# A change to a kernel

A Trainium2 kernel in raw Bass. Each change is traced through the code before it is run; then its result is given, and at the end why.

## The inputs

From the reference program:

~~~python
D_MODEL = 1024
BATCH = 1
SEQ = 256
DEPTH = 1
RW_HEAD_DIM = 64
RW_WIDTH = D_MODEL // 2
RW_HEADS = RW_WIDTH // RW_HEAD_DIM
RW_DECAY_RANK = 64
RW_ICLR_RANK = 64
RW_GATE_RANK = 128
RW_GN_EPS = 64e-5
RET_QK_DIM = 64
RET_QK_WIDTH = D_MODEL // 2
RET_HEADS = RET_QK_WIDTH // RET_QK_DIM
RET_V_DIM = 2 * RET_QK_DIM
RET_V_WIDTH = RET_HEADS * RET_V_DIM
RET_CHUNK = 128
ROPE_BASE = 10000.0
RET_GN_EPS = 1e-5
D_FF = 2816
CONV_WIDTH = 3
RMS_EPS = 1e-6
RW_SIZES = (RW_WIDTH, RW_WIDTH, RW_WIDTH, RW_DECAY_RANK, RW_ICLR_RANK, RW_GATE_RANK)
RET_SIZES = (RET_QK_WIDTH, RET_QK_WIDTH, RET_V_WIDTH, RET_V_WIDTH)
RW_COLS = sum(RW_SIZES)
RET_COLS = sum(RET_SIZES)
IN_SIZES = (RW_COLS, RET_COLS, D_MODEL, D_MODEL)
IN_COLS = sum(IN_SIZES)
DEPTH_2 = 2
N_A_LAYERS = DEPTH_2 // 2
N_B_LAYERS = DEPTH_2 - N_A_LAYERS
SSM_EXPAND = 2
D_INNER = SSM_EXPAND * D_MODEL
SSM_HEAD_DIM = 64
SSM_HEADS = D_INNER // SSM_HEAD_DIM
SSM_GROUPS = 4
SSM_HPG = SSM_HEADS // SSM_GROUPS
def setup_inputs(seed=0):
    out = dict(first_inputs(seed))
    for name, value in second_inputs(seed + 1).items():
        if name != "x":
            out[name + "_2"] = value
    return out
def setup_inputs(seed=0):
    import zlib
    import numpy as np
    out = dict(_drawn_inputs(seed))
    spreads = {}
    factors = {'rw_w2': 8.0,
     'rw_lnx_b': 8.0,
     'ffn_conv_b': 6.115,
     'ssm_conv_b_2': 3.968,
     'kv_norm_w_2': 8.0,
     'k_norm_w_2': 8.0,
     'attn_norm_w_2': 8.0,
     'q_norm_w_2': 8.0,
     'attn_sinks_2': 34.393,
     'ple_norm_w_2': 8.0}
    for name, (base, spread) in spreads.items():
        noise = np.random.default_rng([zlib.crc32(name.encode()), seed]).standard_normal(out[name].shape)
        drawn = base * np.exp(spread * noise) if base else spread * noise
        out[name] = jnp.asarray(drawn.astype(out[name].dtype))
    for name, factor in factors.items():
        out[name] = (out[name] * factor).astype(out[name].dtype)
    return out
~~~

## The kernel

This version passes the check below. Parts that the changes do not touch are left out, as marked.

~~~python
from contextlib import ExitStack
import numpy as np
import concourse.bass as bass
from concourse import mybir
F32 = mybir.dt.float32
F32R = mybir.dt.float32r
I32 = mybir.dt.int32
ALU = mybir.AluOpType
ACT = mybir.ActivationFunctionType
AX = mybir.AxisListType
P = 128
D = 1024
KT = D // P
T = 256
# ... lines 15 to 17 left out
def constants():
# ... lines 19 to 30 left out
    parts["off0L"] = parts["off0"].T
    causal = np.where(col <= row, 0.0, NEG)
    before = np.where(col > row, 0.0, NEG)
# ... lines 34 to 45 left out
RW = (6, 2, 3, 0, 1, 4, 5)
def weight_units():
# ... lines 48 to 57 left out
    for j in RW:
        out.append((f"rw{j}", "w_in", 0, KT, 256 * j, 256))
# ... lines 60 to 115 left out
def build(nc, io, out, where, ncols):
    ctx = ExitStack()
    with ctx:
# ... lines 119 to 132 left out
        lora = sb("lora", [P, 2, 512])
# ... lines 134 to 137 left out
        xT = (sb("xT_upper", [P, KT, T], F32R), sb("xT_lower", [P, KT, T], F32R))
# ... lines 139 to 173 left out
        cc, gT = ar(11280, 4, 256), ar(12304, 4, 256)
# ... lines 175 to 182 left out
        lor = ar(22032, 2, 256)
        inv, invT, t1, lk = ar(23056, 8, P), ar(24080, 8, P), ar(25104, 8, P), ar(11280, 8, P)
        mid = ar(25616, 8)
        yrw = ar(16400, 4, T)
        yrwT = two(15376, 12304, 4, T)
        vr, gr = h, ar(2048, 2, D)
        sg = ar(21520, 2, 2, D)
        qT, kTr = ar(6672, 4, T), ar(7696, 4, T)
        sT = ar(25104, 8, P)
        rst = ar(11280, 4, T)
        orow = ar(13328, 2, D)
        oT = two(17424, 4096, KT, T)
        ro = lora
        mrow, mT = ar(13328, 2, D), two(9232, 11280, KT, T)
        mtmp = ar(19472, 512)
        actT = two(2048, 7680, 22, T)
        acc = ar(13312, 2, 4, T)
        zrow = ar(2048, 2, 2048)
        xbc = ar(6144, 24, T)
        cbm = postw[:, :].rearrange("p (a b) -> p a b", a=2)
        xs = ar(12288, 2, 2048)
        cacc = ar(22528, 4, T)
# ... lines 205 to 210 left out
        ygT = [two(6144 + 2048 * b, 7168 + 2048 * b, 4, T) for b in range(2)]
        prow, pT = ar(2048, 2, T), two(2560, 3072, 2, T)
        psg = ar(3584, 2, 512)
        xT2 = two(20480, 22528, KT, T)
# ... lines 215 to 218 left out
        aqT = ar(15360, 2, 4, T)
        akT = ar(17408, 2, T)
        akr = ar(17920, 2, T)
# ... lines 222 to 224 left out
        aoT = two(9216, 11264, KT, T)
# ... lines 226 to 311 left out
        def _(pe):
# ... lines 313 to 343 left out
            def turned(name, keys, banks, norm=None):
                w = unit(name)
                for c in range(2):
                    ps = take(pe, keys[c], banks[c])
                    for k in range(KT):
                        if norm is not None and c == 0 and k % 4 == 0:
                            xT_ready(norm, 2 + k // 2)
                        last = mm3(ps[:, 0:T], both(w, every, k, slice(c * P, c * P + P)), both(xT, every, k, every),
# ... lines 352 to 364 left out
                                       both(w, every, t % 2, slice(512 * f, 512 * f + 512)), t == 0, t == n - 1)
                            if t == n - 1:
                                fill(last, (key, i, f))
                    if t == n - 1:
                        used(f"{name}{t // 2}", key=(key, 1, 1))
                    elif t % 2:
                        used(f"{name}{t // 2}", last)
            def rows_half(name, half, ps, keys, x, ready=None):
                w = unit(f"{name}.{half}")
                for i in range(2):
                    if ready:
                        ready(2 * half + i + 1)
                    for k in range(4):
                        last = mm3(ps[i][:, :], both(x, every, 4 * half + k, slice(i * P, i * P + P)),
                                   both(w, every, k, every), half + k == 0, half == 1 and k == 3)
                    if half:
                        fill(last, keys[i])
                used(f"{name}.{half}", *((last,) if half == 0 else (None, keys[1])))
            def rows(name, keys, banks, x, ready=None):
                ps = [take(pe, keys[i], banks[i]) for i in range(2)]
                for half in range(2):
                    rows_half(name, half, ps, keys, x, ready)
            def xT_ready(n, pieces):
                pe.wait_ge(sem("xT_lower_ready"), 4 * n + pieces)
            def column_turns(g):
                pe.wait_ge(sem(f"stage_landed{g}"), 16 * len(STAGES[g]))
                n = sum(p[2] for p in STAGES[g])
                turns(("cols", g), 4 + g % 4 if g else 0, [stage[0:n, g, :]])
            pe.wait_ge(sem("ident_landed"), 16)
            column_turns(0)
            norm_turns(0)
            dense_banks = {}
            def dense(place):
                for m in range(*quarters[place]):
                    name, (half, r) = DENSE[m // 8], divmod(m % 8, 4)
                    i, kk = divmod(r, 2)
                    key = lambda t: (name, t)
                    if half == kk == 0:
                        dense_banks[i] = take(pe, key(i), 6 + i)
                    w = unit(f"{name}.{half}")
                    for k in (2 * kk, 2 * kk + 1):
                        last = mm3(dense_banks[i][:, :], both(xT, every, 4 * half + k, slice(i * P, i * P + P)),
                                   both(w, every, k, every), half + k == 0, half == 1 and k == 3)
                    if half and kk:
                        fill(last, key(i))
                    if i and kk:
                        used(f"{name}.{half}", *((last,) if half == 0 else (None, key(1))))
            def lora_product(name, p, bank, a, b):
                ps = take(pe, (name, p), bank)
                fill(mm(ps[:, 0:T], a, b, start=True, stop=True), (name, p))
            for m, j in enumerate(RW):
                turned(f"rw{j}", [("rw", 2 * j), ("rw", 2 * j + 1)], (2 * (m % 2), 2 * (m % 2) + 1),
                       0 if m == 0 else None)
                if m == 0:
                    column_turns(1)
                if m == 1:
                    column_turns(2)
                    column_turns(3)
                if m == 2:
                    column_turns(4)
                    pe.wait_ge(sem("lora_landed"), 48)
                    pe.wait_ge(sem("lora_in"), 2)
                    for p in range(4):
                        c = slice(P * p, P * p + P)
                        lora_product("w", p, 4 + p % 2, lora[0:64, 0, c], lor[0:64, 0, :])
                        lora_product("a", p, 6 + p % 2, lora[64:128, 0, c], pr[64:128, 12, 1:257])
                if m == 3:
                    pe.wait_ge(sem("consts_landed"), 16)
                    pe.wait_ge(sem("kk_squared"), 4)
                    ps = take(pe, ("ss",), 6)
                    for i in range(2):
                        for p in range(4):
# ... lines 437 to 444 stand in the diff
                        ps = take(pe, ("kn", q), 4 + q)
                        for e in range(2):
                            p = 2 * q + e
                            for i in range(2):
                                last = mm(ps[:, T * e + P * i:T * e + P * i + P],
                                          kwide[:, i, P * p:P * p + P], ident, start=True, stop=True)
                        fill(last, ("kn", q))
            dense("bonus")
            pe.wait_ge(sem("rk_ready"), 4)
            for q in range(2):
                ps = take(pe, ("bs", q), 4 + q)
                for e in range(2):
                    last = mm(ps[:, T * e:T * e + T], const("blk"), ex2[:, 2 * q + e, :], start=True, stop=True)
                fill(last, ("bs", q))
            dense("values")
            pe.wait_ge(sem("shifted"), 14)
            for i in range(2):
                turns(("vT", i), 2 + i, [pr[:, 8 + p, 1 + P * i:1 + P * i + P] for p in range(4)])
            dense("decayed")
            pe.wait_ge(sem("decayed"), 1)
            for n in range(2):
                if n == 0:
                    turns(("kbT", 0), 2, [kt[:, p, 0, :] for p in range(4)])
                    turns(("kbT", 1), 3, [bt[:, p, 0, :] for p in range(4)])
                for hd in range(8):
                    p, o = hd // 2, hd % 2
                    r = slice(64 * o, 64 * o + 64)
                    ps = take(pe, ("m", n, hd), hd % 4)
                    mm(ps[:, 0:256], bt[r, p, n, :], zr[r, p, n, :], start=True, stop=True)
                    fill(mm(ps[:, 256:512], kt[r, p, n, :], zr[r, p, n, :], start=True, stop=True), ("m", n, hd))
                for o in range(2):
                    r = slice(64 * o, 64 * o + 64)
                    ps = take(pe, ("L", n, o), 4 + o)
                    for p in range(4):
                        last = mm(ps[:, P * p:P * p + P], zr[r, p, n, 0:P], bt[r, p, n, :], start=True, stop=True)
                    fill(last, ("L", n, o))
                dense(("L", n))
                pe.wait_ge(sem("inv_start"), n + 1)
                for k in range(1, LEVELS):
                    for q in range(2):
                        pe.wait_ge(sem("lk_ready"), 12 * n + 2 * (k - 1) + q + 1)
                        if k > 1:
                            emptied(pe, ("x", n, k - 1, q), ("xt", n, k - 1, q))
                        ps = take(pe, ("t1", n, k, q), 4 + q)
                        for e in range(4):
                            last = mm(ps[:, P * e:P * e + P], lk[:, 4 * q + e, :], inv[:, 4 * q + e, :],
                                      start=True, stop=True)
                        fill(last, ("t1", n, k, q))
                    dense(("t", n, k))
                    for q in range(2):
                        emptied(pe, ("t1", n, k, q))
                        for key, a, b, bank in ((("x", n, k, q), invT, t1, 2 * q), (("xt", n, k, q), t1, invT, 2 * q + 1)):
                            if key[0] == "x" and k == LEVELS - 1:
                                continue
                            ps = take(pe, key, bank)
                            for e in range(4):
                                hd = 4 * q + e
                                last = mm(ps[:, P * e:P * e + P], a[:, hd, :], b[:, hd, :], start=True, stop=True)
                            fill(last, key)
                    dense(("x", n, k))
                if n:
                    pe.wait_ge(sem("qk_rope"), 2)
                    for i in range(2):
                        turns(("qT", i), 2 * i, [qr[:, i, P * p:P * p + P] for p in range(4)])
                    for i in range(2):
                        turns(("kTr", i), 2 * i + 1, [kr[:, i, P * p:P * p + P] for p in range(4)])
                emptied(pe, ("vT", 0), ("vT", 1))
                if n:
                    pe.wait_ge(sem("state_ready"), 1)
                ps = take(pe, ("rhs", n), 4)
                for p in range(4):
                    if n:
# ... lines 517 to 682 left out
            def group_turns(g, i):
                pe.wait_ge(sem("yg_rows"), 2 * g + i + 1)
                turns(("gT", g, i), 7, [xs[:, i, 512 * g + P * j:512 * g + P * j + P] for j in range(4)])
# ... lines 686 to 868 left out
        def _(pool):
# ... lines 870 to 883 left out
            pool.dma_start(lora[0:64, 0, :], io["rw_w2"][0]).then_inc(sem("lora_landed"), 16)
            pool.dma_start(lora[64:128, 0, :], io["rw_a2"][0]).then_inc(sem("lora_landed"), 16)
            pool.dma_start(lora[:, 1, :], io["rw_g2"][0]).then_inc(sem("lora_landed"), 16)
# ... lines 887 to 895 left out
            for n in range(2):
                for k in range(1, LEVELS):
                    if k == 1:
                        pool.wait_ge(sem("mats_ready"), 8 * (n + 1))
                    for q in range(2):
                        if k > 1:
                            full(pool, ("t1", n, k - 1, q))
                        elif n:
                            full(pool, ("t1", 0, LEVELS - 1, q))
                        pool.tensor_tensor(lk[:, 4 * q:4 * q + 4, :], mats[:, 4 * q:4 * q + 4, 0, :],
                                           const(f"off{k}").unsqueeze(1).broadcast_to([P, 4, P]), ALU.mult) \
                            .then_inc(sem("lk_ready"), 1)
            full(pool, ("o", 1, 0))
            full(pool, ("o", 1, 1))
            pool.dma_start(h[:, :, :], io["x"].rearrange("o (i p) d -> p (o i) d", p=P)).then_inc(sem("x_again"), 16)
            pool.wait_ge(sem("h_ready"), 2)
            spread_row(postw[:, :], io["norm_ffn_post"][0], "postw_landed")
            for m in range(2):
                pool.wait_ge(sem("h_ready" if m else "yz_ready"), 8)
                pool.dma_start(prow[:, :, :], io["p_2"][m].rearrange("o (i p) c -> p (o i) c", p=P)) \
                    .then_inc(sem("p_landed"), 16)
        @block.scalar
        def _(act):
            chain = [0]
            def link(ins):
                chain[0] += 1
                ins.then_inc(sem("act_chain"), 1)
                act.wait_ge(sem("act_chain"), chain[0])
            A = act.activation
            split_at = [0]
            def split_to(name, more=0):
                while split_at[0] <= min(index[name] + more + PARTS - 2, len(units) - 1):
                    n = split_at[0]
                    act.wait_ge(unit_landed[n % LOADS], 16 * (n // LOADS + 1))
                    part_free(act, n)
                    A(part(upper, PARTS, n), part(loaded, LOADS, n), ACT.Copy).then_inc(uppers, 1)
                    split_at[0] += 1
            def upper_of(dst, key, k0, i, n=4):
                ps = full(act, key)
                A(dst[0][:, k0:k0 + n, P * i:P * i + P], ps[:, :].rearrange("p (a b) -> p a b", a=n), ACT.Copy) \
                    .then_inc(sem("operand_uppers"), 1)
            def norm_upper(n):
                for x in ((xT2, xT) if n == 4 else (xT,)):
                    for q in range(2):
                        for i in range(2):
                            xs_count[0] += 1
                            act.wait_ge(sem("xT_scaled"), xs_count[0])
                            A(x[0][:, 4 * q:4 * q + 4, P * i:P * i + P],
                              hs[:, i, 512 * q:512 * q + 512].rearrange("p (a b) -> p a b", a=4), ACT.Copy) \
                                .then_inc(sem("xT_upper_ready"), 1)
            xs_count = [0]
            def norm(n):
                for i in range(2):
                    if n == 0:
                        act.wait_ge(sem(f"x_landed{i}"), 16)
                    else:
                        act.wait_ge(sem("h_ready"), 2 * n + i - 1)
                    A(hs[:, i, :], h[:, i, :], ACT.Square, accum_out=ssq[:, i:i + 1]).then_inc(sem("sq_done"), 1)
                    act.wait_ge(sem("sq_done"), 2 * n + i + 1)
                    act.wait_ge(sem("eps_set"), 1)
                    A(rstd[:, i:i + 1], ssq[:, i:i + 1], ACT.Sqrt, scale=1.0 / D, bias=eps6).then_inc(sem("root"), 1)
            def post_norm(key, count):
                for i in range(2):
                    for f in range(2):
                        ps = full(act, (key, i, f))
                        A(hs[:, i, 512 * f:512 * f + 512], ps[:, :], ACT.Square,
                          accum_out=ssq[:, 2 * i + f:2 * i + f + 1]).then_inc(sem("post_sq"), 1)
                act.wait_ge(sem("post_sum"), count)
                A(rstd[:, 0:2], ssq[:, 0:2], ACT.Sqrt, scale=1.0 / D, bias=eps6).then_inc(sem("root2"), 1)
            def copy(dst, key, w=512, func=ACT.Copy):
                ps = full(act, key)
                empty(A(dst, ps[:, 0:w], func), key)
# ... lines 968 to 974 stand in the diff
            def dense(place):
                before, after = quarters[place]
                until = max(before, after - 3)
                for m in range(dense_at[0] + 1, until + 1):
                    name, r = DENSE[(m - 1) // 8], (m - 1) % 8 + 1
                    if r in (6, 8):
                        dense_out(name, 0 if r == 6 else 1)
                    if r in (4, 8):
                        split_to(f"{name}.{r // 4 - 1}", 2)
                dense_at[0] = max(dense_at[0], until)
            def dense_out(name, i):
                if name in ("rq", "rk"):
                    copy((qr if name == "rq" else kr)[:, i, :], (name, i))
                elif name[1] == "v":
                    f = int(name[2])
                    copy(vr[:, i, 512 * f:512 * f + 512], (name, i))
                elif name[1] == "g":
                    f = int(name[2])
                    copy(gr[:, i, 512 * f:512 * f + 512], (name, i), func=ACT.Silu)
                else:
                    f = int(name[2])
                    copy(sg[:, i, f // 2, 512 * (f % 2):512 * (f % 2) + 512], (name, i), func=ACT.Sigmoid)
            act.wait_ge(sem("keep_ready"), 1)
            for m, j in enumerate(RW):
                for c in (2 * j, 2 * j + 1):
                    ps = full(act, ("rw", c))
                    A(pr[:, c, 1:257], ps[:, 0:T], ACT.Identity, scale=keep[:, c:c + 1]).then_inc(sem("rw_kept"), 1)
                split_to(f"rw{j}", 2)
                if m == 1:
                    act.wait_ge(sem("shifted"), 2)
                    A(lor[:, 1, :], pr[:, 13, 1:257], ACT.Sigmoid).then_inc(sem("lora_in"), 1)
                    A(lor[0:64, 0, :], pr[0:64, 12, 1:257], ACT.Tanh).then_inc(sem("lora_in"), 1)
                if m == 2:
                    for p in range(4):
                        act.wait_ge(sem("shifted"), 3 + p)
                        A(ex[:, p, :], pr[:, 4 + p, 1:257], ACT.Square, scale=pc("rw_k_k", p)).then_inc(sem("kk_squared"), 1)
                    for p in range(4):
                        ps = full(act, ("w", p))
                        empty(A(ld[:, p, :], ps[:, 0:T], ACT.Sigmoid, bias=pc("rw_w0", p)), ("w", p))
                        ps = full(act, ("a", p))
                        empty(A(av[:, p, :], ps[:, 0:T], ACT.Sigmoid, bias=pc("rw_a0", p)), ("a", p))
# ... lines 1016 to 1027 stand in the diff
                        .then_inc(sem("knorm_wide"), 1)
                if m == 6:
                    act.wait_ge(sem("cum_ready"), 1)
                    for q in range(2):
                        full(act, ("kn", q))
                    A(ex3[:, :, :], cc[:, :, :], ACT.Exp, scale=K_DECAY).then_inc(sem("e_done"), 1)
                    full(act, ("ss",))
                    A(ex[:, :, :], ld[:, :, :], ACT.Exp, scale=K_DECAY).then_inc(sem("e_done"), 1)
                    act.wait_ge(sem("fcol_in"), 1)
                    A(fcol[:, :], fcol[:, :], ACT.Exp, scale=K_DECAY).then_inc(sem("f_done"), 1)
            dense("bonus")
            for q in range(2):
                full(act, ("bs", q))
            A(ex2[:, :, :], cc[:, :, :], ACT.Exp, scale=-K_DECAY).then_inc(sem("e_done"), 1)
            dense("values")
            for i in range(2):
                copy(vrow[:, i, :], ("vT", i))
            dense("decayed")
            copy(krow[:], ("kbT", 0))
            copy(brow[:], ("kbT", 1))
            for n in range(2):
                dense(("L", n))
                for k in range(1, LEVELS):
                    for q in range(2):
                        copy(t1[:, 4 * q:4 * q + 4, :], ("t1", n, k, q))
                    dense(("t", n, k))
                    dense(("x", n, k))
                    if n == 0 and k == 3:
                        act.wait_ge(sem("angles"), 1)
                        A(cosd[:, :, 0:32], angn[:, :, :], ACT.Sin).then_inc(sem("trig"), 1)
                        A(sind[:, :, 32:64], ang[:, :, :], ACT.Sin).then_inc(sem("trig"), 1)
                if n:
                    for dst, key in ((qT, "qT"), (kTr, "kTr")):
                        for i in range(2):
                            ps = full(act, (key, i))
                            empty(A(dst[:, :, P * i:P * i + P], ps[:, :].rearrange("p (a b) -> p a b", a=4), ACT.Copy),
                                  (key, i))
                copy(rhs[:], ("rhs", n))
                dense(("rhs", n))
                copy(sa[:], ("sa", n))
                dense(("sa", n))
                copy(yrow[:, n, :], ("y", n))
                dense(("y", n))
            dense("R")
            dense(("scores", 0))
            for n in range(2):
                for g in range(2):
                    copy(orow[:, n, 512 * g:512 * g + 512], ("o", n, g))
                if n == 0:
                    dense(("scores", 1))
            def norm_root(count, i, m):
                act.wait_ge(sem("gn_var"), count)
                A(rs8[:, i:m, 0:8], var[:, i:m, 0:8], ACT.Sqrt).then_inc(sem("gn_root"), 1)
            dense("o")
            norm_root(1, 0, 2)
            dense("yT")
            norm_root(2, 0, 1)
            act.wait_ge(sem("yrw_ready"), 1)
            A(yrwT[0][:, :, :], yrw[:, :, :], ACT.Copy).then_inc(sem("yrwT_upper"), 1)
            dense("end")
            norm_root(3, 1, 2)
            for m in range(dense_at[0] + 1, 81):
                name, r = DENSE[(m - 1) // 8], (m - 1) % 8 + 1
                if r in (6, 8):
                    dense_out(name, 0 if r == 6 else 1)
                if r in (4, 8):
                    split_to(f"{name}.{r // 4 - 1}", 2)
            for i in range(2):
                for q in range(2):
                    upper_of(oT, ("oT", i, q), 4 * q, i)
            split_to("bret3", 2)
            for i in range(2):
                for q in range(2):
                    upper_of(mT, ("mT", i, q), 4 * q, i)
            split_to("wo3", 1)
            post_norm("wo", 1)
# ... lines 1104 to 1110 left out
            for j in range(11):
                for c in range(4):
# ... lines 1113 to 1120 left out
                    A(acc[:, j % 2, c, :], ps[:, 0:T], ACT.Identity, bias=fcb(ch), scale=fcw(2, ch)) \
# ... lines 1122 to 1131 left out
            def z_gate(j):
                for i in range(2):
                    copy(zrow[:, i, 512 * j:512 * j + 512], ("z", j, i), func=ACT.Silu)
            def x_rows(q):
                for i in range(2):
                    copy(xs[:, i, 512 * q:512 * q + 512], ("xsT", i, q))
            for c in range(24):
# ... lines 1139 to 1143 left out
                A(cacc[:, c % 4, :], ps[:, 0:T], ACT.Identity, bias=scb(c), scale=scw(3, c)).then_inc(sem("stap0"), 1)
# ... lines 1145 to 1162 left out
            copy(bR[:], ("bR",))
            z_gate(0)
            for n in range(2):
                copy(cbm[:, n, :], ("cb", n))
            split_to("z0.1", 2)
            split_to("z1.0", 2)
            for g in range(4):
                copy(ss0[:, g, :], ("sst", g))
# ... lines 1171 to 1180 left out
            def group_upper(g, i):
                if g >= 2 and i == 0:
                    act.wait_ge(*unit_done[index[f"so{2 * g - 3}"]])
                ps = full(act, ("gT", g, i))
# ... lines 1185 to 1262 left out
            for i in range(2):
                copy(ag[:, i, 0:512], ("ain", 2, i), func=ACT.Silu)
            head_root(3, 8)
            split_to("ain3.0")
            def queries(u):
                for i in range(2):
                    ps = full(act, ("aqT", i, u))
                    empty(A(aqT[:, u, :, P * i:P * i + P], ps[:, :].rearrange("p (a b) -> p a b", a=4), ACT.Copy),
                          ("aqT", i, u))
            queries(0)
            for z in range(len(UNITS)):
                act.wait_ge(sem("sub_ready"), z + 1)
                w = 512 // HEADS[z]
                for e in range(HEADS[z]):
                    s = asb[:, z % 2, w * e:w * e + w]
                    A(s, s, ACT.Exp, bias=mx[:, z % 2, e:e + 1], accum_out=den[:, z, e:e + 1]) \
                        .then_inc(sem("exps"), 1)
                A(dsk[:, z % 2, 0:HEADS[z]], dsk[:, z % 2, 0:HEADS[z]], ACT.Exp).then_inc(sem("sink_exp"), 1)
                if z == 0:
                    split_to("ain3.1")
                copy(aeT[:, z % 2, :], ("eT", z))
                if z == 2:
                    for i in range(2):
                        copy(ag[:, i, 512:1024], ("ain", 3, i), func=ACT.Silu)
                    queries(1)
                if z == 4:
                    upper_of(aoT, ("aoT", 0, 0), 0, 0)
                if z == 8:
                    upper_of(aoT, ("aoT", 1, 0), 0, 1)
                    split_to("ao1")
                if z == 10:
                    upper_of(aoT, ("aoT", 0, 1), 4, 0)
            upper_of(aoT, ("aoT", 1, 1), 4, 1)
            split_to("ao2")
            embedding_upper(1)
            split_to("ao3", 2)
            embed(1)
        @block.vector
        def _(ve):
            chain = [0]
            def link(ins):
                chain[0] += 1
                ins.then_inc(sem("ve_chain"), 1)
                ve.wait_ge(sem("ve_chain"), chain[0])
            TT, TS, STT = ve.tensor_tensor, ve.tensor_scalar, ve.scalar_tensor_tensor
            mul, add, sub, mx_ = ALU.mult, ALU.add, ALU.subtract, ALU.max
            def bc(a, *shape):
                return a.broadcast_to(list(shape))
            def four(ps, a=4):
                return ps[:, :].rearrange("p (a b) -> p a b", a=a)
            split_at, xl, lowered = [0], [0], [0]
            def split_to(name, more=0):
                while split_at[0] <= min(index[name] + more + PARTS - 2, len(units) - 1):
                    n = split_at[0]
                    ve.wait_ge(uppers, n + 1)
                    TT(part(lower, LOADS, n), part(loaded, LOADS, n), part(upper, PARTS, n).bitcast(F32), sub) \
                        .then_inc(lowers, 1)
                    split_at[0] += 1
            def lower_of(dst, key, k0, i, n=4):
                lowered[0] += 1
                ve.wait_ge(sem("operand_uppers"), lowered[0])
                ps = full(ve, key)
                c = (slice(None), slice(k0, k0 + n), slice(P * i, P * i + P))
                empty(TT(dst[1][c], four(ps, n), dst[0][c].bitcast(F32), sub), key)
            link(ve.memset(eps6, 1e-6))
            ve.nop().then_inc(sem("eps_set"), 1)
            def columns(g):
                m = sum(p[2] for p in STAGES[g])
                ps = full(ve, ("cols", g))
                empty(ve.tensor_copy(cols[:, STAGE_AT[g]:STAGE_AT[g] + m], ps[:, 0:m]), ("cols", g))
                emptied(ve, ("cols", g))
            def norm(n, name, r0=0):
                for i in range(2):
                    ve.wait_ge(sem("root"), 2 * n + i + 1)
                    link(ve.reciprocal(rstd[:, i:i + 1], rstd[:, i:i + 1]))
# ... lines 1338 to 1344 stand in the diff
                        ps = full(ve, ("nT", n, i, q))
                        g = cols[:, colat[(w, r0)] + 4 * q:colat[(w, r0)] + 4 * q + 4]
                        if x is xT and n == 4:
                            ve.wait_ge(sem("xT2_lower_ready"), p + 1)
                        TT(four(hs[:, i, 512 * q:512 * q + 512]), four(ps), bc(g.unsqueeze(2), P, 4, P), mul) \
                            .then_inc(sem("xT_scaled"), 1)
                    def lower_piece(p):
                        q, i = divmod(p, 2)
                        xl[0] += 1
                        ve.wait_ge(sem("xT_upper_ready"), xl[0])
                        c = (slice(None), slice(4 * q, 4 * q + 4), slice(P * i, P * i + P))
                        TT(x[1][c], four(hs[:, i, 512 * q:512 * q + 512]), x[0][c].bitcast(F32), sub) \
# ... lines 1357 to 1362 stand in the diff
                            scale(p + 2)
                for i in range(2):
                    for q in range(2):
                        empty(ve.nop(), ("nT", n, i, q))
            def post_norm(key, n):
                ve.wait_ge(sem("post_sq"), 4 * n)
                v = ssq[:, :].rearrange("p (a b) -> p a b", a=2)
                link(TT(rstd[:, 2:4], v[:, :, 0], v[:, :, 1], add))
                ve.tensor_copy(ssq[:, 0:2], rstd[:, 2:4]).then_inc(sem("post_sum"), 1)
                ve.wait_ge(sem("root2"), n)
                link(ve.reciprocal(rstd[:, 0:2], rstd[:, 0:2]))
                ve.wait_ge(sem("postw_landed"), 16 * n)
                ve.wait_ge(sem("x_again"), 16)
                for i in range(2):
                    for f in range(2):
                        c = slice(512 * f, 512 * f + 512)
                        ps = full(ve, (key, i, f))
                        empty(STT(out=tmph[:, i, c], in0=ps[:, :], scalar=rstd[:, i:i + 1], in1=postw[:, c],
                                  op0=mul, op1=mul), (key, i, f))
                    emptied(ve, (key, i, 0), (key, i, 1))
                    TT(h[:, i, :], h[:, i, :], tmph[:, i, :], add).then_inc(sem("h_ready"), 1)
            norm(0, "norm_mix_pre")
            split_to(f"rw{RW[1]}")
            columns(1)
            link(TS(keep[:, :], pcs("rw_mu", 14), -1.0, 1.0, mul, add))
            link(TS(om[:, :], pcs("rw_k_a", 4), -1.0, 1.0, mul, add))
            ve.nop().then_inc(sem("keep_ready"), 1)
            r_, k_, v_ = pr[:, 0:4, 1:257], pr[:, 4:8, 1:257], pr[:, 8:12, 1:257]
            s4 = lambda a: a.rearrange("p a (n t) -> p a n t", n=2)
            dense_at = [0]
            def dense(place):
                before, after = quarters[place]
                until = max(before, after - 3)
                for m in range(dense_at[0] + 1, until + 1):
                    name, r = DENSE[(m - 1) // 8], (m - 1) % 8 + 1
                    if r in (4, 8):
                        split_to(f"{name}.{r // 4 - 1}", 2)
                dense_at[0] = max(dense_at[0], until)
            def angles():
                ve.wait_ge(sem("consts_landed"), 16)
                ve.wait_ge(sem("pos_landed"), 32)
                link(ve.tensor_copy(posf[:, :], posi[:, :]))
                link(TT(ang[:, :, :], bc(posf[:, :].unsqueeze(2), P, 4, 32), bc(const("inv").unsqueeze(1), P, 4, 32), mul))
                magic = 1.5 * 2.0 ** 23
                link(TS(angn[:, :, :], ang[:, :, :], 1.0 / (2 * np.pi), magic, mul, add))
                link(TS(angn[:, :, :], angn[:, :, :], magic, None, sub))
                two_pi = 2 * np.pi
                c1 = float(np.float32(6.28125))
                c2 = float((two_pi - c1) // 2.0 ** -19 * 2.0 ** -19)
                for piece in (c1, c2, two_pi - c1 - c2):
                    link(STT(out=ang[:, :, :], in0=angn[:, :, :], scalar=-piece, in1=ang[:, :, :], op0=mul, op1=add))
                link(TS(ang[:, :, :], ang[:, :, :], 3.1415925, -3.1415925, ALU.min, mx_))
                link(TS(angn[:, :, :], ang[:, :, :], float(np.pi / 2), None, add))
                link(TS(cosd[:, :, 32:64], angn[:, :, :], float(np.pi), -two_pi, ALU.is_gt, mul))
                link(TT(angn[:, :, :], angn[:, :, :], cosd[:, :, 32:64], add))
                TS(angn[:, :, :], angn[:, :, :], 3.1415925, -3.1415925, ALU.min, mx_).then_inc(sem("angles"), 1)
            def angle_rows():
                ve.wait_ge(sem("trig"), 2)
                link(ve.tensor_copy(cosd[:, :, 32:64], cosd[:, :, 0:32]))
                link(TS(sind[:, :, 0:32], sind[:, :, 32:64], -1.0, None, mul))
            for m, j in enumerate(RW):
                for c in ((13, 12) if m == 0 else (2 * j, 2 * j + 1)):
                    ps = full(ve, ("rw", c))
                    ve.wait_ge(sem("rw_kept"), 2 * m + 2)
                    ins = STT(out=pr[:, c, 2:257], in0=ps[:, 0:T - 1], scalar=pc("rw_mu", c), in1=pr[:, c, 2:257],
                              op0=mul, op1=add)
                    ins.then_inc(sem("shifted"), 1)
# ... lines 1430 to 1441 stand in the diff
                    emptied(ve, ("ss",))
                    ve.nop().then_inc(sem("knorm_in"), 1)
                    emptied(ve, ("w", 0), ("w", 1), ("w", 2), ("w", 3))
                    for p in range(4):
                        for n in range(2):
                            c = slice(P * n, P * n + P)
                            ins = ve.tensor_tensor_scan(cc[:, p, c], bc(const("ones")[:, 0:1], P, P), ld[:, p, c], 0.0,
                                                        mul, add)
                            ins.then_inc(sem("scan"), 1)
                    ve.wait_ge(sem("knorm_root"), 1)
                    ve.reciprocal(kroot[:, :, :], kroot[:, :, :]).then_inc(sem("knorm_ready"), 1)
                    ve.wait_ge(sem("scan"), 8)
                    link(ve.tensor_copy(fcol[:, :], cc[:, :, 191]))
                    c4 = cc[:, :, :].rearrange("p a (n t) -> p (a n) t", n=2)
                    link(ve.tensor_copy(mid, c4[:, :, 63]))
                    link(TT(c4, c4, bc(mid.unsqueeze(2), P, 8, P), sub))
                    link(TT(ld[:, :, :], cc[:, :, :], ld[:, :, :], sub))
                    ve.nop().then_inc(sem("cum_ready"), 1)
                    TT(fcol[:, :], fcol[:, :], cc[:, :, 127], add).then_inc(sem("fcol_in"), 1)
                if m == 5:
                    for p in range(4):
                        ps = full(ve, ("kn", p // 2))
                        e = T * (p % 2)
                        ins = STT(out=kn[:, p, :], in0=k_[:, p, :], scalar=pc("rw_k_k", p), in1=ps[:, e:e + T],
                                  op0=mul, op1=mul)
                        if p % 2:
                            empty(ins, ("kn", p // 2))
                    emptied(ve, ("kn", 0), ("kn", 1))
                    ve.wait_ge(sem("ka"), 4)
                    link(TT(k_, k_, ex2[:, :, :], mul))
                    for p in range(4):
                        STT(out=ex2[:, p, :], in0=r_[:, p, :], scalar=pc("rw_r_k", p), in1=k_[:, p, :],
                            op0=mul, op1=mul).then_inc(sem("rk_ready"), 1)
            dense("bonus")
            z_ = zr[:, :, :, 0:P]
            rr = zr[:, :, :, P:256]
            ve.wait_ge(sem("e_done"), 2)
            TT(rr, s4(r_), s4(ex3[:, :, :]), mul)
            TT(ld[:, :, :], kn[:, :, :], av[:, :, :], mul).then_inc(sem("kav"), 1)
            STT(out=z_, in0=s4(kn[:, :, :]), scalar=-1.0, in1=s4(ex[:, :, :]), op0=mul, op1=mul)
            ve.wait_ge(sem("e_done"), 3)
            ve.wait_ge(sem("kav"), 1)
            TT(bt[:, :, :, :], s4(ld[:, :, :]), s4(ex2[:, :, :]), mul)
            TT(kt[:, :, :, :], s4(k_), s4(ex2[:, :, :]), mul).then_inc(sem("decayed"), 1)
            dense("values")
            emptied(ve, ("vT", 0), ("vT", 1))
            for p in range(4):
                ps = full(ve, ("bs", p // 2))
                e = T * (p % 2)
                ins = TT(v_[:, p, :], v_[:, p, :], ps[:, e:e + T], mul)
                if p % 2:
                    empty(ins, ("bs", p // 2))
            dense("decayed")
            incl = const("incl")
            both_masks = consts[:, where["strict"][0]:where["strict"][0] + 2 * P]
            h8 = lambda a, n=8: a[:, :, :].rearrange("p i (a b) -> p i a b", a=n)
            def rope_tile(x, n, tab, t1_, t2_, dst):
                c = bc(cosd[:, tab, :].unsqueeze(1), P, n, 64)
                s1 = bc(sind[:, tab, 0:32].unsqueeze(1), P, n, 32)
                s2 = bc(sind[:, tab, 32:64].unsqueeze(1), P, n, 32)
                TT(t1_, x, c, mul)
                TT(t2_[:, :, 0:32], x[:, :, 32:64], s1, mul)
                link(TT(t2_[:, :, 32:64], x[:, :, 0:32], s2, mul))
                link(TT(dst, t1_, t2_, add))
            def rope_piece(z):
                x, g = ((qr, "gq"), (kr, "gk"))[z // 2]
                i = z % 2
                emptied(ve, ("rq", i), ("rk", i))
                t = [ro[:, m, :].rearrange("p (a b) -> p a b", a=8) for m in range(2)]
                v = h8(x)[:, i, :, :]
                rope_tile(v, 8, i, t[0], t[1], v)
                ins = TT(v, v, bc(const(g).unsqueeze(2), P, 8, 64), mul)
# ... lines 1514 to 1646 left out
            TT(yrw[:, :, :], yrw[:, :, :], gT[:, :, :], mul).then_inc(sem("yrw_ready"), 1)
# ... lines 1648 to 1688 left out
            for j in range(11):
                b = j % 2
                for c in range(4):
# ... lines 1692 to 1698 left out
                    for tap in (1, 0):
                        sft = 2 - tap
                        a = acc[:, b, c, sft:T]
                        ins = STT(out=a, in0=ps[:, 0:T - sft], scalar=fcw(tap, ch), in1=a, op0=mul, op1=add)
# ... lines 1703 to 1740 left out
            for c in range(24):
# ... lines 1742 to 1745 left out
                for sft in (1, 2, 3):
                    a = cacc[:, c % 4, sft:T]
                    ins = STT(out=a, in0=ps[:, 0:T - sft], scalar=scw(3 - sft, c), in1=a, op0=mul, op1=add)
# ... lines 1749 to 1812 left out
            def group_lower(g, i):
                ve.wait_ge(sem("yg_upper"), 8 * g + 4 * i + 4)
                ps = full(ve, ("gT", g, i))
# ... lines 1816 to 1820 left out
                empty(ins, ("gT", g, i))
                emptied(ve, ("gT", g, i))
# ... lines 1823 to 1982 left out
def kernel(**inputs):
# ... lines 1984 to 1992 left out
    out = nc.dram_tensor("out", (1, T, D), F32, kind="ExternalOutput").ap()
# ... lines 1994 to 1996 left out
~~~

## The check

Each version is built for the chip and then run in the instruction-level simulator with its race detector on. The run must end, and the outputs must be finite and agree with the reference within bounds. A version can fail by a data race, a semaphore race, a deadlock, NaN or inf, wrong values, a read of memory that it has not written, or a refusal by the build. The simulator fills memory that was never written with NaN and refuses most reads of bytes that still belong to an earlier tile. The race detector takes semaphore waits and drains, with what follows from them, as order. Queue order serves between TensorE's matmuls and transposes, except in the row-tile case below; on another engine it does not order a compute instruction's write after an earlier compute instruction's read, whatever the distance. It also counts as data races, when nothing orders them, two engines on one PSUM bank and 32-partition quadrant, reads included; two matmuls from different row tiles of one tiling mode into one bank and quadrant; and two Pool instructions in which different Q7 cores both read or both write the same 16 partitions, the cores being counted from each operand's start partition. A wait on an engine's compute instruction covers its earlier compute instructions. Most reads of SBUF or PSUM bytes last written under another tensor's name are refused, padding included.

## Change 1, to the kernel above

~~~diff
--- before.py
+++ after.py
@@ -437,8 +437,9 @@
                             last = mm(ps[:, 8 * i + 2 * p:8 * i + 2 * p + 2], ex[:, p, P * i:P * i + P],
                                       const("blk")[:, 0:P:64], start=True, stop=True)
                     fill(last, ("ss",))
+                if m == 4:
                     for p in range(4):
-                        lora_product("g", p, 4 + p % 2, lora[:, 1, P * p:P * p + P], lor[:, 1, :])
+                        lora_product("g", p, 6 + p % 2, lora[:, 1, P * p:P * p + P], lor[:, 1, :])
                 if m == 5:
                     pe.wait_ge(sem("knorm_wide"), 1)
                     for q in range(2):
@@ -968,7 +969,7 @@
             act.wait_ge(sem("eps_set"), 1)
             A(rstd[:, 3:4], eps6, ACT.Sqrt)
             norm(0)
-            split_to(f"rw{RW[0]}")
+            split_to(f"rw{RW[0]}", -1)
             norm_upper(0)
             split_to(f"rw{RW[1]}")
             dense_at = [0]
@@ -1016,12 +1017,13 @@
                 if m == 3:
                     act.wait_ge(sem("knorm_in"), 1)
                     A(kroot[:, :, :], knorm[:, :, :], ACT.Sqrt).then_inc(sem("knorm_root"), 1)
-                    for p in range(4):
-                        copy(gT[:, p, :], ("g", p), T)
                     emptied(act, ("a", 0), ("a", 1), ("a", 2), ("a", 3))
                     for p in range(4):
                         A(ex2[:, p, :], av[:, p, :], ACT.Identity, scale=pc("rw_k_a", p), bias=om[:, p:p + 1]) \
                             .then_inc(sem("ka"), 1)
+                if m == 5:
+                    for p in range(4):
+                        copy(gT[:, p, :], ("g", p), T)
                 if m == 4:
                     act.wait_ge(sem("knorm_ready"), 1)
                     A(kwide.rearrange("p i (a b) -> p i a b", a=8), kroot.unsqueeze(3).broadcast_to([P, 2, 8, 64]), ACT.Copy) \
@@ -1338,7 +1340,6 @@
                     TS(hs[:, i, :], h[:, i, :], rstd[:, i:i + 1], None, mul).then_inc(sem("rows_scaled"), 1)
                 if n == 0:
                     columns(0)
-                    split_to(f"rw{RW[0]}")
                 for x, w in (((xT2, "kv_norm_w_2"), (xT, name)) if n == 4 else ((xT, name),)):
                     def scale(p):
                         q, i = divmod(p, 2)
@@ -1357,6 +1358,8 @@
                             .then_inc(sem("xT2_lower_ready" if x is xT2 else "xT_lower_ready"), 1)
                     scale(0)
                     scale(1)
+                    if n == 0:
+                        split_to(f"rw{RW[0]}", -1)
                     for p in range(4):
                         lower_piece(p)
                         if p < 2:
@@ -1430,12 +1433,12 @@
                 for c in (2 * j, 2 * j + 1):
                     ve.wait_ge(sem("shifted"), 2 * m + 2)
                     empty(ve.nop(), ("rw", c))
+                if m == 2:
+                    columns(4)
                 split_to(f"rw{j}", 2)
                 if m == 1:
                     columns(2)
                     columns(3)
-                if m == 2:
-                    columns(4)
                 if m == 3:
                     ps = full(ve, ("ss",))
                     empty(TS(knorm[:, :, :], ps[:, 0:16].rearrange("p (a b) -> p a b", a=2), 1e-24, None, mx_), ("ss",))
~~~

### Trace

1. The hunks in order.
 - PE: the `("g", p)` products leave the `m == 3` block for a new `m == 4` block, and their banks change from `4 + p % 2` to `6 + p % 2`.
 - ACT: the first split becomes `split_to(f"rw{RW[0]}", -1)`.
 - ACT: `copy(gT[:, p, :], ("g", p), T)` leaves `m == 3` for a new `m == 5` block.
 - VE: `split_to(f"rw{RW[0]}")` after `columns(0)` goes away, and `split_to(f"rw{RW[0]}", -1)` appears after `scale(1)`.
 - VE: `columns(4)` moves ahead of `split_to(f"rw{j}", 2)` at m = 2.

2. Operands of the moved products. `lora[:, 1, ...]` is landed and waited for at PE m = 2 by `lora_landed` 48, and `lor[:, 1, :]` by `lora_in` 2. Both waits precede m = 4 on PE. `lor` spans arena words 22032 to 22544 and `gT` spans 12304 to 13328, apart from `cc` at 11280 to 12304. VE's scan into `cc` therefore does not touch `gT`. The operands close.

3. Bank users by hand. Bank 6 holds a0, then a2, then `("ss",)` at m = 3, then g0 and g2. Bank 7 holds a1, a3, g1, g3. Banks 4 and 5 go from w2 and w3 directly to `("kn", 0)` and `("kn", 1)`. VE empties `("ss",)` with its TS at m = 3, so g0 can take bank 6; ACT empties a3 at m = 2, so g1 can take bank 7.

4. Does `take` wait for the previous occupant? Its body is left out. At m = 2, however, w0 and w2 both go into bank 4 through `lora_product`, with only `take` between the fills. ACT reads w0 and marks it with `empty(...)`. Since the passing version is free of races on that bank, the wait for w0's release must come from `take`. So g2 into bank 6 waits for g0's release, and g3 into bank 7 waits for g1's.

5. Who releases g0? Only `copy(gT[:, p, :], ("g", p), T)`, which calls `empty(A(...), key)`. It now sits in ACT's m = 5 iteration. That iteration starts with `for c in (2 * j, 2 * j + 1): ps = full(act, ("rw", c))`. With `RW = (6, 2, 3, 0, 1, 4, 5)`, m = 5 gives j = 4 and c = 8, 9.

6. Who fills `("rw", 8)`? PE's `turned("rw4", ...)`, the first action of PE's m = 5 iteration. The PE order is: turned rw1 (m = 4), g0, g1, g2, g3, then turned rw4 (m = 5). PE stands at `take` for g2 until g0 is empty. ACT stands at `full(act, ("rw", 8))` until PE has passed g2. Each waits for the other.

7. Could ACT's source order save it, since `if m == 5` is written ahead of `if m == 4`? The two tests belong to different iterations, so at m = 4 ACT does only the `kwide` work. At m = 5 the full on rw 8 is ahead of the copies. Before the change both sides stood at m = 3: ACT needed rw 0 and 1, issued before g0, so g0 was copied while PE stood at g2. The cycle is new, and arises on every schedule.

8. Does something fail earlier? The ACT split with `-1` runs one unit fewer before `norm_upper(0)`; the following `split_to(f"rw{RW[1]}")` catches up, because `split_at` counts on. VE's `split_to(..., -1)` waits `uppers` at n + 1 for exactly the units ACT split with the same bound before `norm_upper(0)`. It therefore needs nothing from `xT_scaled`. VE's catch-up stands after its `norm(0)`, while PE's first product needs both the unit and `xT`, neither of which waits for PE beyond the turns already issued.

9. `columns(4)` earlier on VE: PE issues `column_turns(4)` right after turned rw3 at m = 2, needing only its bank and the stage landing. Bank 4's previous user is `("cols", 0)`, emptied in `norm(0)`. VE reaches it after `full` on rw 6 and 7 and `shifted` 6, which its own queue raises. No cycle is formed there, and the release of bank 4 for w0 comes sooner.

10. VE at m = 3: it waits for `("ss",)`, `knorm_root` and the w releases, all reached before the PE stop at m = 4. The m = 3 work can finish. `ka` is raised by ACT at m = 3 after the a releases, so it is unaffected by the move.

11. Weighing: the early split and column moves close. The g products form a certain PE and ACT cycle: PE at bank 6 for g2, ACT at `("rw", 8)`. The forecast is a deadlock, with no earlier race or unwritten read seen in the printed lines.

Verdict before the run: it deadlocks (chance of passing: 3 in 100).

### Result

The version deadlocked.

~~~text
DeadlockException: Deadlock detected!
simulate(): machine quiescent with 27 timeline(s) still parked — deadlock:
  core 0 I-376: parked on SemWait { wait: SyncWait { sync_type: semaphore, id: 121, ant_name: Some("psum_emptied6"), wait_mode: sem_ge_imm, wait_value: Some(6), wait_reg: None }, receive_overhead_ns: 29 }
  core 0 I-6064: parked on SemWait { wait: SyncWait { sync_type: semaphore, id: 110, ant_name: Some("psum_full3"), wait_mode: sem_ge_imm, wait_value: Some(3), wait_reg: None }, receive_overhead_ns: 0 }
  core 0 I-6330: parked on SemWait { wait: SyncWait { sync_type: semaphore, id: 168, ant_name: Some("mats_ready"), wait_mode: sem_ge_imm, wait_value: Some(8), wait_reg: None }, receive_overhead_ns: 35 }
[cut]
~~~

## Trying a fix

Step 6 found this fault. PE's I-376, `psum_emptied6` at 6, fits g2 waiting for g0's release. The printed `psum_full3` at 3 fits `("rw", 9)`, bank 3's third `rw` fill, likely awaited by a loader. ACT can copy g0 at m = 4. The message is cut.

~~~diff
--- before.py
+++ after.py
@@ -1022,5 +1022,5 @@
                         A(ex2[:, p, :], av[:, p, :], ACT.Identity, scale=pc("rw_k_a", p), bias=om[:, p:p + 1]) \
                             .then_inc(sem("ka"), 1)
-                if m == 5:
+                if m == 4:
                     for p in range(4):
                         copy(gT[:, p, :], ("g", p), T)
~~~

At m = 4 ACT needs only `("rw", 2)` and `("rw", 3)`, which PE fills before g0. The copies then free banks 6 and 7 while PE stands at g2 and g3, so PE reaches rw4. The copies stay ahead of the `kwide` write, as before the change. The products, banks and early splits of the change remain. The main risk is left-out code: a buffer sharing words with `lor`, or a fault behind the deadlock in the early splits. Chance of passing: 88 in 100.

The patched version passed the check.

The run confirms that the cycle is gone and that no fault stood behind it in the simulator; the patched version was not run on a chip. The patch cures the fault and keeps the moved products, their new banks and the early splits. It gives up only the copies' place at m = 5. The loader behind `psum_full3` is a guess at left-out lines. The `lor` overlap does not need left-out code: the printed `sg` spans 21520 to 25616 and covers `lor`, but ACT writes it only in the dense part after the `RW` loop, when its `gT` copies have already waited for the g products. Nor are `("rw", 2)` and `("rw", 3)` all that ACT needs at m = 4: `split_to(f"rw{j}", 2)` stands ahead of the copies and waits for landed units and in `part_free`, whose body is left out. The pass shows that these waits close no cycle in the simulator. The splits and `columns(4)` passed only together.

## Why change 1 failed

The rule comes from the code: two in-order instruction streams whose semaphore waits cross never proceed. An engine that evacuates a reused bank must not first wait for the reusing fill or for anything that the filling engine issues after it. Before the change the products and the copies both stood at `m == 3`, where ACT's earlier waits needed only fills issued ahead of g0. A chip would hang too, as the Trainium skill's page on debugging hangs lists unsatisfiable waits as a cause (not run).

The trace in hindsight. The forecast was right. Step 6, prepared by step 5, decided it. Step 9 is false: "Bank 4's previous user is `("cols", 0)`"; `4 + g % 4 if g else 0` puts group 0 in bank 0, and only group 4 in bank 4. Step 3's "Bank 6 holds a0, then a2" leaves out `("cols", 2)` before a0, and likewise `("cols", 3)` before a1 in bank 7. Neither touches the cycle. Step 4 inferred the wait in `take`, whose body is left out; the `psum_emptied6` wait supports it. The patched version's pass bears out, for the simulator, what steps 8 and 9 concluded about the moved splits and `columns(4)`, that they form no cycle: it keeps both.

To carry over. When matmul groups that reuse PSUM banks, or their evacuation, move to another loop iteration, check that before it evacuates a bank the evacuating engine waits neither for the group that reuses that bank nor for anything the matmul engine issues after that group.
